# A change to a kernel

A Trainium2 kernel in raw Bass. Each change is traced through the code before it is run; then its result is given, and at the end why.

## The inputs

From the reference program:

~~~python
D_MODEL = 1024
BATCH = 1
SEQ = 256
DEPTH = 2
N_A_LAYERS = DEPTH // 2
N_B_LAYERS = DEPTH - N_A_LAYERS
LRU_WIDTH = D_MODEL * 3 // 2
LRU_BLOCKS = 16
LRU_BLOCK_W = LRU_WIDTH // LRU_BLOCKS
CONV_WIDTH = 4
LRU_C = 8.0
N_Q_HEADS = 16
N_KV_HEADS = 2
GROUP = N_Q_HEADS // N_KV_HEADS
HEAD_DIM = 64
ATT_WIDTH = N_Q_HEADS * HEAD_DIM
WINDOW = 128
BLOCK = 128
EPS = 1e-6
DEPTH_2 = 1
N_HEADS_MOBA = 8
N_HEADS_SB = 8
D_MOBA = N_HEADS_MOBA * HEAD_DIM
D_SB = N_HEADS_SB * HEAD_DIM
MOBA_BLOCK = 256
MOBA_TOP_K = 3
Q_CHUNK = 128
ROPE_THETA = 500000.0
ROPE_DIM = HEAD_DIM // 4
D_FF = 2816
FFN_RES = 0.5
D_IN = 3 * D_MOBA + 3 * D_SB + 2 * D_MODEL
NEG = -1e30
_drawn_inputs = setup_inputs
def setup_inputs(seed=0):
    out = dict(first_inputs(seed))
    for name, value in second_inputs(seed + 1).items():
        if name != "x":
            out[name + "_2"] = value
    return out
def setup_inputs(seed=0):
    import zlib
    import numpy as np
    out = dict(_drawn_inputs(seed))
    spreads = {}
    factors = {'a_norm_g': 5.197,
     'a_gate_r_b': 8.0,
     'a_gate_i_b': 8.0,
     'kv_norm_g': 8.0,
     'k_norm_g': 8.0,
     'b_norm_g': 8.0,
     'q_norm_g': 8.0,
     'sinks': 41.343,
     'ffn1_norm_2': 21.744,
     'mix_norm_2': 21.824,
     'b_gate_2': 200.0,
     'ffn2_norm_2': 23.864}
    for name, (base, spread) in spreads.items():
        noise = np.random.default_rng([zlib.crc32(name.encode()), seed]).standard_normal(out[name].shape)
        drawn = base * np.exp(spread * noise) if base else spread * noise
        out[name] = __import__('jax').numpy.asarray(drawn.astype(out[name].dtype))
    for name, factor in factors.items():
        out[name] = (out[name] * factor).astype(out[name].dtype)
    return out
~~~

## The kernel

This version passes the check below. Parts that the changes do not touch are left out, as marked.

~~~python
from contextlib import ExitStack
import numpy as np
import concourse.bass as bass
from concourse import mybir
F32 = mybir.dt.float32
F32R = mybir.dt.float32r
I32 = mybir.dt.int32
ACT = mybir.ActivationFunctionType
ALU = mybir.AluOpType
AX = mybir.AxisListType
P = 128
T = 256
TB = T // P
D = 1024
KD = D // P
LRU = 1536
LT = LRU // P
# ... lines 18 to 25 left out
FT = DFF // P
EPS = 1e-6
SCALE = HD ** -0.5
FFN_RES = 0.5
# ... lines 30 to 38 left out
HALF = 4 * T
RING = 4
# ... lines 41 to 46 left out
H_RI = [8, 14, 16, 18]
def half_of(chunk):
    return 2 * chunk + 2 * sum(h <= 2 * chunk + 2 * g for g, h in enumerate(H_RI))
SPLIT_BY_DVE = range(24, 30)
CONV_W, CONV_B, BR, BI, LAM = 0, 48, 60, 72, 84
# ... lines 52 to 55 left out
IDENT, TRI, DIST, CMASK, SBMASK, FREQ = 0, 128, 256, 512, 768, 1152
# ... lines 57 to 61 left out
SWA_LO = {2: 11, 3: 12, 7: 13, 10: 14, 12: 15, 15: 16}
LAG = 4
MIX_TURN = {5: 0, 6: 1, 7: 2, 8: 3}
MOBA_FILL = [1] * 12
STICK_FILL = [1, 2, 2, 1, 1, 2, 1, 1, 2, 1, 0, 2, 0]
def fill(counts, first, r):
    return range(first + sum(counts[:r]), first + sum(counts[:r + 1]))
# ... lines 69 to 74 stand in the diff
    c = np.zeros((P, N_CONST), np.float32)
    p = np.arange(P)[:, None]
    j = np.arange(P)[None, :]
    c[:, IDENT:IDENT + P] = p == j
    c[:, TRI:TRI + P] = p >= j
    k = np.arange(T)[None, :]
    dist = P + p - k
# ... lines 82 to 88 left out
def build(nc, I, out):
    ctx = ExitStack()
    with ctx:
        def sb(name, shape, dt=F32):
            return ctx.enter_context(nc.sbuf_tensor(name, shape, dt))
        def sem(name):
            return ctx.enter_context(nc.semaphore(name))
        stage = sb("stage", [P, 2, 2, HALF])
        w_hi = sb("w_hi", [P, RING, HALF], F32R)
        w_lo = sb("w_lo", [P, RING, HALF], F32R)
        gate_st = sb("gate_st", [P, 2, 2, GATE_COLS])
        xres = sb("xres", [P, KD, T])
        a_hi = sb("a_hi", [P, 30, T], F32R)
        a_lo = sb("a_lo", [P, 30, T], F32R)
        arena = sb("arena", [P, 62, T])
        rows_n = sb("rows_n", [KD, P])
        rows_a = sb("rows_a", [ROWS_A, P])
        rows_b = sb("rows_b", [ROWS_B, P])
        par_n = sb("par_n", [P, KD])
        par_a = sb("par_a", [P, ROWS_A])
        par_b = sb("par_b", [P, ROWS_B])
        con = sb("con", [P, N_CONST])
        ones = sb("ones", [P, P])
        eps = sb("eps", [P, 1])
        pos = sb("pos", [P, TB], I32)
        angle = sb("angle", [P, 3, TB * ROT])
        sink = sb("sink", [P, NQ])
        cosine = sb("cosine", [P, TB, 2 * ROT])
        sine = sb("sine", [P, TB, 2 * ROT])
        half_pi = sb("half_pi", [P, 1])
        q_gain = sb("q_gain", [P, 1])
        lam = sb("lam", [P, 8, LT])
        n_ms = sb("n_ms", [P, TB])
# ... lines 122 to 127 stand in the diff
        top = sb("top", [P, 2 * (NQ + NH)])
        ntop = sb("ntop", [P, 2 * (NQ + NH)])
        rsum = sb("rsum", [P, 2 * (NQ + NH)])
        esink = sb("esink", [P, 2 * (NQ + NH)])
        rden = sb("rden", [P, 2 * (NQ + NH)])
        bank = [ctx.enter_context(nc.psum_tensor(f"bank{b}", [P, 512], F32)) for b in range(8)]
        def tiles(t, n=1):
            return arena[:, t:t + n, :].rearrange("p t n -> p (t n)")
        flat = arena[:, :, :].rearrange("p t n -> p (t n)")
        SQ, XNF = 24, 32
        XB, GATE, RR, II, AA = 0, 12, 24, 36, 48
        gate_hi = tiles(AA, 14).rearrange("p (g w n) -> p g w n", g=2, w=2)
        x_in, con_in = sem("x_in"), sem("con_in")
        rows_n_in, rows_a_in, rows_b_in = sem("rows_n_in"), sem("rows_a_in"), sem("rows_b_in")
        pos_in, sink_in, id_in = sem("pos_in"), sem("sink_in"), sem("id_in")
        stage_in = [sem(f"stage_in{q}") for q in range(4)]
        gate_in = [sem("gate_in0"), sem("gate_in1")]
        set_done = sem("set_done")
        hi_done, w_done, ring_free = sem("hi_done"), sem("w_done"), sem("ring_free")
        acc_done, x_ready, sq_ready, ms_ready = sem("acc_done"), sem("x_ready"), sem("sq_ready"), sem("ms_ready")
        std_ready, rstd_ready, rb_ready, rb_sb = sem("std_ready"), sem("rstd_ready"), sem("rb_ready"), sem("rb_sb")
        xn_ready, xh_ready, xl_ready = sem("xn_ready"), sem("xh_ready"), sem("xl_ready")
        par_t, par_ready, lam_e, lam_step, lam_ready = (
            sem(n) for n in ("par_t", "par_ready", "lam_e", "lam_step", "lam_ready"))
        conv_b, conv_s, conv_x, xbh, xbl = sem("conv_b"), sem("conv_s"), sem("conv_x"), sem("xbh"), sem("xbl")
        ri_sig = sem("ri_sig")
        lru_a, lru_t, lru_aa, lru_m, lru_s, lru_bx, lru_b, lru_h, lru_silu = (
            sem(n) for n in ("lru_a", "lru_t", "lru_aa", "lru_m", "lru_s", "lru_bx", "lru_b", "lru_h", "lru_silu"))
        gate_raw, y_f, y_hi, y_lo = sem("gate_raw"), sem("y_f"), sem("y_hi"), sem("y_lo")
        qg_ready = sem("qg_ready")
        hn_inv, hi_dve = sem("hn_inv"), sem("hi_dve")
        v_raw, tok_raw = sem("v_raw"), sem("tok_raw")
        sq_add, sq_sum = sem("sq_add"), sem("sq_sum")
        q_raw, hn_sq, hn_sum, hn_std, hn_tok, hn_turn, hn_done = (
            sem(n) for n in ("q_raw", "hn_sq", "hn_sum", "hn_std", "hn_tok", "hn_turn", "hn_done"))
        bias_ready, s_done, s_max, s_neg, p_exp, den_sum, den_inv, p_norm, t_done, t_out, o_done, o_out = (
            sem(n) for n in ("bias_ready", "s_done", "s_max", "s_neg", "p_exp", "den_sum", "den_inv", "p_norm",
                             "t_done", "t_out", "o_done", "o_out"))
        ff_g, ff_u, m_val = sem("ff_g"), sem("ff_u"), sem("m_val")
        silu_b, yb_f, yb_hi, yb_lo = sem("silu_b"), sem("yb_f"), sem("yb_hi"), sem("yb_lo")
        ff_silu, ff_f, ff_hi, ff_lo = sem("ff_silu"), sem("ff_f"), sem("ff_hi"), sem("ff_lo")
        trig_s, trig_r, trig_abs, trig_ready = sem("trig_s"), sem("trig_r"), sem("trig_abs"), sem("trig_ready")
        m_raw, rope_a, rope_done = sem("m_raw"), sem("rope_a"), sem("rope_done")
        rope_turn, rope_out = sem("rope_turn"), sem("rope_out")
        z_done, z_sb, sb_abs, sb_exp, sb_ln, sp_done, c_done, d_done, w_exp = (
            sem(n) for n in ("z_done", "z_sb", "sb_abs", "sb_exp", "sb_ln", "sp_done", "c_done", "d_done", "w_exp"))
# ... lines 174 to 180 stand in the diff
                    return (gate_st, gate_hi)[g // 2][:, g % 2, n - h, :], gate_in[g // 2], 16 * 2 * len(GATE_PIECES)
            chunk = next(c for c in range(C_END) if half_of(c) == n - n % 2)
            return stage[:, chunk % 2, n % 2, :], stage_in[2 * (chunk % 2) + n % 2], 16 * (chunk // 2 + 1)
        def wide(t3):
            return t3.rearrange("p t n -> p (t n)")
        def score_buf(n):
            return flat[:, 24 * T + n % (LAG + 1) * SC:24 * T + (n % (LAG + 1) + 1) * SC]
# ... lines 188 to 207 left out
        ident = con[:, IDENT:IDENT + P]
        GAINS = [par_n[:, :]] + [par_b[:, g:g + KD] for g in (KV_G, B_G, F1_G, MIX_G, F2_G, FIN_G)]
        block = ctx.enter_context(nc.Block())
        @block.sync
        def _(sp):
            sp.dma_start(ident, I["constants"][:, IDENT:IDENT + P]).then_inc(id_in, 16)
            sp.dma_start(rows_n[:, :], I["a_norm_g"].rearrange("o (k p) -> (o k) p", p=P)).then_inc(rows_n_in, 16)
            xt = I["x"].rearrange("o (b p) d -> p (o b) d", p=P)
            sp.dma_start(tiles(0, 8).rearrange("p (b d) -> p b d", b=TB), xt).then_inc(x_in, 16)
            def load(chunk, src, first=None):
                n = src.shape[1] // 2
                for h in range(2):
                    if first is not None:
                        sp.wait_ge(w_done, first + h)
# ... lines 222 to 243 left out
            def pairs(chunk, wa, wb):
                base = split(chunk - 2)
                with sp.Fori(0, DFF // T) as i:
                    load(chunk, col(wa, i), base + i * 4)
                    load(chunk + 1, col(wb, i), base + 2 + i * 4)
            w_in, w_out = I["a_w_in"][0], I["a_w_out"][0]
# ... lines 250 to 252 left out
            stream(C_KV, 1, lambda j: col(I["w_kv"], j))
            stream(C_Q, 8, lambda j: col(I["b_w_in"][0], j))
            stream(C_BO, 4, lambda j: row(I["b_w_out"][0], j))
            pairs(C_F1, I["ffn1_w_gate_2"][0], I["ffn1_w_up_2"][0])
            stream(C_D1, 11, lambda j: row(I["ffn1_w_down_2"][0], j))
            stream(C_MIX, 20, lambda j: col(I["w_in_2"][0], j))
            stream(C_BR, 2, lambda j: row(I["w_branch_moba_2"][0], j))
            stream(C_BR + 2, 2, lambda j: row(I["w_branch_sb_2"][0], j))
            stream(C_WO, 4, lambda j: row(I["w_out_2"][0], j))
# ... lines 262 to 270 stand in the diff
            pool.memset(ones[:, :], 1.0).then_inc(set_done, 1)
            pool.memset(eps[:, :], EPS).then_inc(set_done, 1)
            pool.memset(half_pi[:, :], float(np.pi / 2)).then_inc(set_done, 1)
            pool.memset(gate_st[:, :, :, :], 0.0).then_inc(set_done, 1)
            pool.memset(tiles(AA, 14), 0.0).then_inc(set_done, 1)
            for pair, place in enumerate((gate_st, gate_hi)):
                pool.wait_ge(set_done, 4 + pair)
                for w, name in enumerate(("a_gate_r_w", "a_gate_i_w")):
                    blocks = I[name][0].rearrange("(g b) i j -> b i g j", b=4)
# ... lines 280 to 282 left out
            for first, name, n in ((F1_G, "ffn1_norm_2", KD), (MIX_G, "mix_norm_2", KD), (F2_G, "ffn2_norm_2", KD),
                                   (B_GATE, "b_gate_2", 2 * KD), (B_G, "b_norm_g", KD)):
                pool.dma_start(rows_b[first:first + n, :], I[name].rearrange("o (k p) -> (o k) p", p=P))\
                    .then_inc(rows_b_in, 16)
            for first, name in ((KV_G, "kv_norm_g"), (FIN_G, "final_norm_2")):
                pool.dma_start(rows_b[first:first + KD, :], I[name].rearrange("(k p) -> k p", p=P))\
                    .then_inc(rows_b_in, 16)
            for h in range(2):
                pool.dma_start(rows_b[K_G:K_G + 1, h * HD:(h + 1) * HD], I["k_norm_g"].rearrange("(o d) -> o d", o=1))\
                    .then_inc(rows_b_in, 16)
                pool.dma_start(rows_b[Q_G:Q_G + 1, h * HD:(h + 1) * HD], I["q_norm_g"]).then_inc(rows_b_in, 16)
            pool.dma_start(con[:, P:N_CONST], I["constants"][:, P:N_CONST]).then_inc(con_in, 16)
            pool.dma_start(pos[:, :], I["positions_2"].rearrange("o (b p) -> p (o b)", p=P),
                           allow_slow_non_contiguous=True).then_inc(pos_in, 16)
            pool.dma_start(sink[:, :], I["sinks"].to_broadcast([P, NQ])).then_inc(sink_in, 16)
# ... lines 298 to 317 left out
            def square_sums(n):
                def square(b):
                    x = wide(xres[:, 2 * b:2 * b + 2, :])
                    pool.wait_ge(x_ready, 4 * n + b + 1)
                    pool.tensor_tensor(tiles(SQ + 2 * b, 2), x, x, ALU.mult).then_inc(sq_ready, 1)
                def plus(a, b, w):
                    pool.tensor_tensor(tiles(SQ + a, w), tiles(SQ + a, w), tiles(SQ + b, w), ALU.add).then_inc(sq_add, 1)
                square(0)
                square(1)
                pool.wait_ge(sq_ready, 4 * n - 2)
# ... lines 328 to 330 left out
                pool.wait_ge(sq_ready, 4 * n)
# ... lines 332 to 335 left out
                pool.tensor_tensor(tiles(SQ), tiles(SQ), tiles(SQ + 1), ALU.add).then_inc(sq_sum, 1)
# ... lines 337 to 345 left out
            pool.wait_ge(hn_done, 1)
            for r in range(-3, NQ + 2):
                if r + 3 < NQ:
                    if r >= 3:
                        pool.wait_ge(s_max, 2 * (r - 2))
                    pool.tensor_scalar(dist_bias(r + 3), con[:, DIST:DIST + T], -SLOPES[r + 3], 1.0, ALU.mult, ALU.mult)\
                        .then_inc(bias_ready, 1)
# ... lines 353 to 366 stand in the diff
            def passes(dst, slot, c, k, start, stop):
                for n, (w, a) in enumerate(SPLIT):
                    mm = pe.matmul(dst, w[:, slot, c:c + P],
                                   a[:, k, :] if isinstance(k, int) else wide(a[:, bass.ds(k, 1), :]),
                                   start=start and n == 0, stop=stop and n == 2, skip_group_check=True)
                return mm
            def by_token(dst, slot, c, n, k, tb, start, stop):
                for i, (w, a) in enumerate(SPLIT):
                    mm = pe.matmul(dst, a[:, k, tb * P:(tb + 1) * P], w[:, slot, c:c + n],
                                   start=start and i == 0, stop=stop and i == 2, skip_group_check=True)
                return mm
            def col_half(chunk, h, b, first_tile=0, normed=None, ready=None, token=False):
                half = half_of(chunk) + h
                pe.wait_ge(w_done, half + 1 if ready is None else ready)
                for kk in range(4):
                    k = 4 * h + kk
                    if normed is not None:
                        pe.wait_ge(xl_ready, KD * normed + k + 1)
                    if token:
                        for tb in range(TB):
                            mm = by_token(bank[b][:, tb * T:(tb + 1) * T], half % RING, kk * T, T,
                                          first_tile + k, tb, k == 0 and tb == 0, k == KD - 1)
                        continue
                    for m in range(2):
                        mm = passes(bank[b][:, m * T:(m + 1) * T], half % RING, kk * T + m * P,
                                    first_tile + k, k == 0 and m == 0, k == KD - 1)
                mm.then_inc(ring_free, 1)
# ... lines 394 to 396 left out
            def row_half(chunk, h, k, acc=(0, 1, 2, 3), first=False, last=None, ready=None, later=None):
                half = half_of(chunk) + h
                pe.wait_ge(w_done, half + 1 if ready is None else ready)
                for m in range(KD):
                    if later is not None and m == KD // 2:
                        pe.wait_ge(*later)
                    mm = passes(bank[acc[m // 2]][:, (m % 2) * T:(m % 2 + 1) * T], half % RING, m * P, k,
                                first and m % 2 == 0, last is not None)
# ... lines 405 to 410 stand in the diff
                    mm = pe.matmul(bank[b][:, tb:tb + 1], tiles(SQ)[:, tb * P:(tb + 1) * P], ones[:, 0:1],
                                   start=True, stop=True)
                mm.then_inc(ms_ready, 1)
            def roots(n, b):
                pe.wait_ge(rstd_ready, n + 1)
                for tb in range(TB):
                    mm = pe.matmul(bank[b][:, tb * P:(tb + 1) * P], n_rstd[:, tb:tb + 1].to_broadcast([P, P]),
                                   ident, start=True, stop=True)
                mm.then_inc(rb_ready, 1)
            pe.wait_ge(id_in, 16)
            pe.wait_ge(rows_n_in, 16)
            pe.transpose(bank[5][:, 0:KD], rows_n[:, :], con[0:KD, IDENT:IDENT + KD]).then_inc(par_t, 1)
            pe.wait_ge(x_in, 16)
            xtok = tiles(0, 8).rearrange("p (b d) -> p b d", b=TB)
            for m in range(KD):
                for tb in range(TB):
                    c = (m % 2) * T + tb * P
                    mm = pe.transpose(bank[m // 2][:, c:c + P], xtok[:, tb, m * P:(m + 1) * P], ident)
                if m % 2:
                    mm.then_inc(acc_done, 1)
                if m == 3:
                    roots(0, 6)
            def gates(g):
                banks = ((0, 1, 2), (3, 6, 7))[g % 2]
                for w in range(2):
                    half = H_RI[g] + w
                    pe.wait_ge(w_done, half + 1)
# ... lines 438 to 444 left out
                    for k, m, c in GATE_TILES:
                        q = 3 * w + m
                        done[m] += 1
                        mm = passes(bank[banks[q // 2]][:, (q % 2) * T:(q % 2 + 1) * T], half % RING, c, 8 + 3 * g + k,
                                    done[m] == 1 and q % 2 == 0, done[m] == (2, 3, 2)[m])
                    mm.then_inc(ring_free, 1)
            for c in range(6):
# ... lines 452 to 456 left out
                if c == 0:
                    pe.wait_ge(rows_a_in, 16 * 5)
                    pe.wait_ge(x_ready, 4)
# ... lines 460 to 482 left out
            def head_turn(n):
# ... lines 484 to 487 left out
                for m in range(2):
                    for tb in range(TB):
                        mm = pe.transpose(bank[6 + n % 2][:, m * T + tb * P:m * T + (tb + 1) * P],
                                          src[:, tb * T + m * P:tb * T + (m + 1) * P], ident)
                mm.then_inc(hn_turn, 1)
# ... lines 493 to 525 left out
            def turn(n):
# ... lines 527 to 530 left out
                for c in range(3):
                    mm = pe.transpose(bank[2 + n % 2][:, c * P:(c + 1) * P], p[:, c * P:(c + 1) * P], ident)
                mm.then_inc(t_done, 1)
# ... lines 534 to 571 left out
            def ffn(n, c_pair, c_down, normed):
                first = n * (FT // 2)
                def pair(j, i=0, normed=None):
                    if j >= 2:
                        pe.wait_ge(ff_u, first + j - 1 + i * 2)
                    for u in range(2):
                        for h in range(2):
                            half = half_of(c_pair) + 4 * j + 2 * u + h
                            col_half(c_pair + u, h, 6 - 2 * (j % 2) + u, normed=normed if u == 0 else None,
                                     ready=half + 1 + i * 8)
                            if j == 0 and (u, h) == (1, 1):
                                mean_squares(2 * n + 2, 2)
                            if j == 1 and (u, h) == (0, 0):
                                roots(2 * n + 2, 3)
                pair(0, normed=normed)
                pair(1)
                pair(2)
# ... lines 589 to 594 stand in the diff
                        row_half(c_down + c, h, 8 + 2 * c + h, first=c == 0 and h == 0)
                base = half_of(c_down)
                with pe.Fori(0, 4) as i:
                    for c in range(2):
                        pe.wait_ge(ff_lo, i * 2 + (first + c + 3))
                        for h in range(2):
                            row_half(c_down + c, h, i * 4 + (12 + 2 * c + h), ready=i * 4 + (base + 5 + 2 * c + h))
                pe.wait_ge(ff_lo, first + 11)
                row_half(c_down + 10, 0, 8 + 20)
                row_half(c_down + 10, 1, 8 + 21, last=acc_done)
# ... lines 605 to 616 left out
            for j in range(12):
# ... lines 618 to 622 left out
                if j in MIX_TURN:
# ... lines 624 to 627 left out
                    for t in range(2):
                        for tb in range(TB):
                            mm = pe.transpose(bank[6][:, t * T + tb * P:t * T + (tb + 1) * P],
                                              mix_tok(n)[:, tb * T + t * P:tb * T + (t + 1) * P], ident)
                    mm.then_inc(rope_turn, 1)
# ... lines 633 to 651 left out
            for r in range(NH + 5):
# ... lines 653 to 672 left out
                if r >= 5:
# ... lines 674 to 677 left out
                    values(h, 6 + h // 4, [v[:, tb * 512 + h * HD:tb * 512 + (h + 1) * HD] for tb in range(TB)], stick_z(h))
# ... lines 679 to 681 left out
            for c in range(2):
                for h in range(2):
                    row_half(C_BR + c, h, 8 + 2 * c + h, first=c == 0 and h == 0, last=br_done if c and h else None)
            pe.wait_ge(m_raw, 16)
            pe.wait_ge(ym_lo, 4)
            for c in range(2):
                for h in range(2):
                    row_half(C_BR + 2 + c, h, 12 + 2 * c + h, acc=(4, 5, 6, 7), first=c == 0 and h == 0,
                             last=br_done if c and h else None)
            pe.wait_ge(mg_a, 4)
            for c in range(4):
                for h in range(2):
                    pe.wait_ge(mg_lo, sum(t <= 2 * c + h for t, _ in MERGED))
# ... lines 695 to 715 stand in the diff
                return nc.scalar.activation(out_, in_, func, **kw)
            def hi(n, i=0, step=0):
                if n >= half_of(C_END) or n in SPLIT_BY_DVE:
                    return
                src, landed, count = source(n)
                act.wait_ge(landed, count + i * (16 * step // 4))
# ... lines 722 to 734 stand in the diff
            def norm(n, half, sets):
                act.preload_act_table(ACT.Sqrt)
                for h in range(3):
                    hi(half + h)
                for b in range(4):
                    act.wait_ge(x_ready, 4 * n + b + 1)
                    for k in (2 * b, 2 * b + 1):
                        gained_hi(*sets[0], k)
                hi(half + 3)
                for s, dst in sets[1:]:
                    for k in range(KD):
                        gained_hi(s, dst, k)
            act.preload_act_table(ACT.Sqrt)
            act.wait_ge(rows_n_in, 16)
            for first, name, n in ((CONV_B, "a_conv_b", LT), (BR, "a_gate_r_b", LT), (BI, "a_gate_i_b", LT),
                                   (LAM, "a_lambda", LT)):
                act.dma_start(rows_a[first:first + n, :], I[name].rearrange("o (k p) -> (o k) p", p=P))\
                    .then_inc(rows_a_in, 16)
            act.dma_start(rows_a[CONV_W:CONV_W + CONV * LT, :],
                          I["a_conv_w"].rearrange("o c (k p) -> (o c k) p", p=P)).then_inc(rows_a_in, 16)
            act.wait_ge(set_done, 3)
            act.wait_ge(x_in, 16)
            f(tiles(SQ, 4), tiles(0, 4), ACT.Square, accum_out=n_ms[:, 0:1]).then_inc(ms_ready, 1)
            act.wait_ge(ms_ready, 2)
            f(n_std[:, :], n_ms[:, :], ACT.Sqrt, scale=1.0 / D, bias=eps[:, 0:1]).then_inc(std_ready, 1)
            def normalised_hi(k):
                act.wait_ge(xn_ready, k + 1)
                f(a_hi[:, k, :], tiles(XNF + k), ACT.Copy).then_inc(xh_ready, 1)
            def input_out(b):
                f(wide(xres[:, 2 * b:2 * b + 2, :]), bank[b][:, :], ACT.Copy).then_inc(x_ready, 1)
# ... lines 765 to 774 left out
            def xb_hi(c):
                act.wait_ge(conv_x, 2 * c + 2)
                f(wide(a_hi[:, 8 + 2 * c:10 + 2 * c, :]), tiles(XB + 2 * c, 2), ACT.Copy).then_inc(xbh, 1)
            x_end = {half_of(c) + 1: c for c in range(6)}
            gate_end = {H_RI[g] + 1: g for g in range(LG)}
            for n in range(half_of(C_G)):
                if n - 1 in x_end:
                    xb_hi(x_end[n - 1])
                if n == 7:
                    f(lam[:, 0, :], par_a[:, LAM:LAM + LT], ACT.Abs).then_inc(lam_e, 1)
                    act.wait_ge(lam_e, 1)
                    f(lam[:, 1, :], lam[:, 0, :], ACT.Exp, scale=-1.0).then_inc(lam_e, 1)
                if n not in x_end:
                    hi(n + 4)
                act.wait_ge(ring_free, n + 1)
                if n in x_end:
# ... lines 791 to 793 left out
                    for m in range(2):
                        t = 2 * c + m
                        f(tiles(XB + t), bank[4 + c % 2][:, m * T:(m + 1) * T], ACT.Identity,
                          scale=par_a[:, CONV_W + 3 * LT + t:CONV_W + 3 * LT + t + 1],
                          bias=par_a[:, CONV_B + t:CONV_B + t + 1]).then_inc(conv_b, 1)
                    hi(n + 4)
                if n in gate_end:
                    g = gate_end[n]
                    for q in range(6):
                        w, t = q // 3, 3 * g + q % 3
                        b = bank[((0, 1, 2), (3, 6, 7))[g % 2][q // 2]]
                        y = f(tiles((RR, II)[w] + t), b[:, (q % 2) * T:(q % 2 + 1) * T], ACT.Sigmoid,
                              bias=par_a[:, (BR, BI)[w] + t:(BR, BI)[w] + t + 1])
# ... lines 807 to 818 left out
            def lru_root(g):
                act.wait_ge(lru_m, g + 1)
                f(tiles(RR + 3 * g, 3), tiles(RR + 3 * g, 3), ACT.Sqrt, scale=-1.0).then_inc(lru_s, 1)
# ... lines 822 to 830 left out
            def silu(c):
# ... lines 832 to 834 left out
                else:
                    act.wait_ge(ring_free, 22 + 2 * c)
                    f(tiles(GATE + 2 * c, 2), bank[4 + c % 2][:, :], ACT.Silu).then_inc(lru_silu, 1)
            def y_up(g):
                act.wait_ge(y_f, g + 1)
                f(wide(a_hi[:, 8 + 3 * g:11 + 3 * g, :]), tiles(XB + 3 * g, 3), ACT.Copy).then_inc(y_hi, 1)
# ... lines 841 to 858 left out
            def tok_out(n):
                act.wait_ge(ring_free, half_of(C_KV) + 2 + 2 * n)
# ... lines 861 to 863 left out
                for tb in range(TB):
                    y = f(by_tok(n)[:, tb * w:(tb + 1) * w], bank[swa_bank(n)][:, tb * T:tb * T + w], ACT.Identity,
                          scale=n_rstd[:, tb:tb + 1])
# ... lines 867 to 870 left out
                f(tok_sq(n), by_tok(n), ACT.Square).then_inc(hn_sq, 1)
# ... lines 872 to 875 left out
            def head_out(n):
                act.wait_ge(hn_turn, n + 1)
                f(tiles(41, 2) if n == 0 else tiles(2 * n - 2, 2), bank[6 + n % 2][:, :], ACT.Identity,
                  scale=par_b[:, K_G:K_G + 1] if n == 0 else q_gain[:, 0:1]).then_inc(hn_done, 1)
            act.wait_ge(qg_ready, 1)
            def swa_slot(j):
                if j == 3:
                    root(1)
                if j == 4:
                    act.wait_ge(rstd_ready, 2)
# ... lines 886 to 897 left out
            def softmax_exp(n, sinks=None):
# ... lines 899 to 901 left out
                e = f(s[:, P:SC], s[:, P:SC], ACT.Exp, bias=ntop[:, 2 * n + 1:2 * n + 2],
                      accum_out=rsum[:, 2 * n + 1:2 * n + 2])
# ... lines 904 to 912 left out
            def out_hi(c):
                act.wait_ge(yb_f, c + 1)
                f(wide(a_hi[:, 8 + 2 * c:10 + 2 * c, :]), tiles(16 + 2 * c, 2), ACT.Copy).then_inc(yb_hi, 1)
# ... lines 916 to 944 left out
            def ffn(n, c_pair, c_down):
                first, base = n * (FT // 2), half_of(c_pair) + 4
                def pair(j, i=0):
# ... lines 948 to 954 left out
                    act.wait_ge(ff_g, first + j + 1 + i * 2)
# ... lines 956 to 960 left out
                    act.wait_ge(ff_f, first + j + 1 + i * 2)
# ... lines 962 to 968 left out
                if n == 0:
                    act.wait_ge(trig_r, 1)
                    r, r_abs = (angle[:, i, :].rearrange("p (b n) -> p b n", b=TB) for i in (1, 2))
                    f(sine[:, :, 0:ROT], r, ACT.Sin, scale=-1.0).then_inc(trig_abs, 1)
# ... lines 973 to 986 left out
            def mix_values(c):
                act.wait_ge(ring_free, half_of(C_MIX) + 2 * c + 2)
                for tb in range(TB):
                    at = (16 if c < 6 else 20) * T + tb * 512 + (c % 2) * T
                    v = f(flat[:, at:at + T], bank[4 + c % 2][:, tb * T:(tb + 1) * T], ACT.Identity,
                          scale=n_rstd[:, tb:tb + 1])
                v.then_inc(m_val, 1)
            def branch_hi(b):
                act.wait_ge(o_done, NQ + 4 * b + 4)
                f(wide(a_hi[:, 8 + 2 * b:10 + 2 * b, :]), bank[6 + b % 2][:, :], ACT.Copy).then_inc(ym_hi, 1)
            H_M = half_of(C_MIX)
            def mix_slot(j):
                if j == 3:
                    root(3)
                if j in MIX_TURN:
                    n = MIX_TURN[j]
                    act.wait_ge(rope_turn, n + 1)
                    f(tiles(2 * n, 2), bank[6][:, :], ACT.Copy, scale=SCALE if n < 2 else 1.0).then_inc(rope_out, 1)
# ... lines 1005 to 1022 left out
            for r in range(NH + 5):
                if r < NH:
# ... lines 1025 to 1029 left out
                    f(stick_ln(r), stick_ln(r), ACT.Exp, scale=-1.0).then_inc(sb_exp, 1)
                    act.wait_ge(sb_exp, r + 1)
                    f(stick_ln(r), stick_ln(r), ACT.Ln, bias=ones[:, 0:1]).then_inc(sb_ln, 1)
# ... lines 1033 to 1044 left out
            H_B = half_of(C_BR)
            for m in range(2 * KD):
                f(tiles(32 + m), tiles(32 + m), ACT.Sigmoid, bias=par_b[:, B_GATE + m:B_GATE + m + 1]).then_inc(g_sig, 1)
# ... lines 1048 to 1051 left out
            for i, (t, n) in enumerate(MERGED):
                act.wait_ge(mg_f, i + 1)
                f(wide(a_hi[:, 16 + t:16 + t + n, :]), tiles(t, n), ACT.Copy).then_inc(mg_hi, 1)
                if i == 2:
                    hi(H_B + 10)
                    hi(H_B + 11)
                if i == 3:
                    hi(H_B + 12)
            for h in range(13, 16):
                hi(H_B + h)
# ... lines 1062 to 1073 stand in the diff
                if n >= half_of(C_END):
                    return
                src, landed, count = source(n)
                w = src.shape[-1]
                if n in SPLIT_BY_DVE:
                    dve.wait_ge(landed, count)
                    dve.wait_ge(ring_free, n - RING + 1)
                    dve.tensor_copy(w_hi[:, n % RING, 0:w], src).then_inc(hi_dve, 1)
# ... lines 1082 to 1084 left out
                dve.tensor_tensor(w_lo[:, n % RING, 0:w], src, w_hi[:, n % RING, 0:w].bitcast(F32), ALU.subtract)\
                    .then_inc(w_done, 1)
            def low(dst, src, n):
                return dve.tensor_tensor(dst_lo(dst, n), src, dst_hi(dst, n).bitcast(F32), ALU.subtract)
            def dst_lo(t, n):
                return wide(a_lo[:, t:t + n, :])
            def dst_hi(t, n):
                return wide(a_hi[:, t:t + n, :])
            NEXT = [0, C_KV, C_F1, C_MIX, C_F2, C_END]
            def add(n, b, scale=1.0):
                if b == 3:
                    dve.wait_ge(ring_free, half_of(NEXT[n]))
                else:
                    dve.wait_ge(acc_done, 3 * n + b + 2)
                x, acc = wide(xres[:, 2 * b:2 * b + 2, :]), bank[(0, 1, 4, 5)[b] if n == 2 else b]
                dve.scalar_tensor_tensor(x, acc[:, :], scale, x, ALU.mult, ALU.add).then_inc(x_ready, 1)
# ... lines 1101 to 1103 left out
            def root_inv(n):
                dve.wait_ge(std_ready, n + 1)
                dve.reciprocal(n_rstd[:, :], n_std[:, :]).then_inc(rstd_ready, 1)
            def gained_lo(s, dst, k):
                dve.wait_ge(xh_ready, KD * s + k + 1)
                dve.scalar_tensor_tensor(a_lo[:, dst + k, :], xres[:, k, :], GAINS[s][:, k:k + 1],
                                         a_hi[:, dst + k, :].bitcast(F32), ALU.mult, ALU.subtract).then_inc(xl_ready, 1)
# ... lines 1111 to 1129 left out
            def rooted(t, b, scale=1.0):
                y = tiles(t, 2).rearrange("p (t n) -> p t n", t=2)
                x = bank[b][:, :].rearrange("p (t n) -> p t n", t=2)
                by = spread[:, :].unsqueeze(1).to_broadcast([P, 2, T])
                if scale == 1.0:
                    return dve.tensor_tensor(y, x, by, ALU.mult)
                return dve.scalar_tensor_tensor(y, x, scale, by, ALU.mult, ALU.mult)
            dve.wait_ge(x_in, 16)
            dve.tensor_tensor_reduce(tiles(SQ + 4, 4), tiles(4, 4), tiles(4, 4), 1.0, 0.0, ALU.mult, ALU.add,
                                     accum_out=n_ms[:, 1:2]).then_inc(ms_ready, 1)
            dve.wait_ge(par_t, 1)
            dve.tensor_copy(par_n[:, :], bank[5][:, 0:KD]).then_inc(par_ready, 1)
            root_inv(0)
            def normalised(k):
                dve.wait_ge(acc_done, k // 2 + 1)
                dve.scalar_tensor_tensor(tiles(XNF + k), bank[k // 2][:, (k % 2) * T:(k % 2 + 1) * T], GAINS[0][:, k:k + 1],
                                         spread[:, :], ALU.mult, ALU.mult).then_inc(xn_ready, 1)
            def normalised_lo(k):
                dve.wait_ge(xh_ready, k + 1)
                low(k, tiles(XNF + k), 1).then_inc(xl_ready, 1)
# ... lines 1150 to 1213 left out
            def lru_square(g):
# ... lines 1215 to 1217 left out
                dve.scalar_tensor_tensor(r, tiles(XB + 3 * g, 3), 1.0, r, ALU.add, ALU.mult).then_inc(lru_m, 1)
# ... lines 1219 to 1225 left out
            def gate_out(c):
                dve.wait_ge(ring_free, 22 + 2 * c)
# ... lines 1228 to 1278 left out
            def head_scaled(n):
                dve.wait_ge(hn_std, n + 1)
                c = head_cols(n)
                dve.reciprocal(head_inv[:, c], head_std[:, c]).then_inc(hn_inv, 1)
# ... lines 1283 to 1291 left out
            def swa_out(s):
                dve.wait_ge(ring_free, half_of(C_KV) + 2 + 2 * s)
                rooted(2 * s - 2, swa_bank(s)).then_inc(q_raw, 1)
            dve.wait_ge(qg_ready, 1)
            def swa_slot(j):
                if j == 3:
                    root_inv(1)
                if j == 4:
                    dve.wait_ge(rstd_ready, 2)
                    roots_out(1)
                    dve.wait_ge(tok_raw, 1)
                    for tb in range(TB):
                        dve.tensor_scalar(tiles(44)[:, tb * P:(tb + 1) * P], bank[4][:, tb * T + P:(tb + 1) * T],
                                          n_rstd[:, tb:tb + 1], 1.0, ALU.mult, ALU.mult).then_inc(v_raw, 1)
# ... lines 1306 to 1316 left out
            def masked_max(n, bias, floor):
# ... lines 1318 to 1321 left out
                for q, (c, w) in enumerate(((0, P), (P, T))):
                    dve.tensor_tensor_reduce(s[:, c:c + w], ps[:, c:c + w], bias[:, T - w:T], 1.0, floor, ALU.add, ALU.max,
                                             accum_out=top[:, 2 * n + q:2 * n + q + 1]).then_inc(s_max, 1)
# ... lines 1325 to 1327 left out
            def inverse_sum(n, sinks):
# ... lines 1329 to 1331 left out
                if sinks:
                    dve.tensor_tensor(esink[:, c], esink[:, c], rsum[:, c], ALU.add).then_inc(den_sum, 1)
                    dve.wait_ge(den_sum, n + 1)
                    total = esink
                dve.reciprocal(rden[:, c], total[:, c]).then_inc(den_inv, 1)
# ... lines 1337 to 1376 left out
            def angles():
# ... lines 1378 to 1388 left out
                step(dve.tensor_scalar(t, r, 1.0 / TWO_PI, ROUND, ALU.mult, ALU.add))
                step(dve.tensor_scalar(turns, t, -ROUND, 1.0, ALU.add, ALU.mult))
                for part in TURN_PARTS:
                    step(dve.scalar_tensor_tensor(r, turns, -part, r, ALU.mult, ALU.add))
                dve.tensor_scalar(r, r, -PI_LOW, PI_LOW, ALU.max, ALU.min).then_inc(trig_r, 1)
            def ffn(n, c_pair, c_down):
                first, base = n * (FT // 2), half_of(c_pair) + 4
                def pair(j, i=0):
# ... lines 1397 to 1399 left out
                    if j == 0:
                        lo(base + 2)
                        root_inv(2 * n + 2)
                        lo(base + 3)
                        roots_out(2 * n + 2)
                    dve.wait_ge(ring_free, base + 4 * j - 2 + i * 8)
                    rooted(40 + 2 * (j % 2), 6 - 2 * (j % 2)).then_inc(ff_g, 1)
# ... lines 1407 to 1413 stand in the diff
                    if j:
                        lo(base + 4 * j + 3, i, 8)
                    dve.wait_ge(ff_hi, first + j + 1 + i * 2)
                    if j < 3:
                        low(8 + 2 * j, hid, 2).then_inc(ff_lo, 1)
                    else:
                        at = bass.ds(i * 4 + (8 + 2 * j), 2)
                        dve.tensor_tensor(wide(a_lo[:, at, :]), hid, wide(a_hi[:, at, :]).bitcast(F32), ALU.subtract)\
                            .then_inc(ff_lo, 1)
# ... lines 1423 to 1429 left out
                base_d = half_of(c_down) + 4
# ... lines 1431 to 1437 left out
            def rope(n):
# ... lines 1439 to 1450 left out
                dve.tensor_tensor(x[:, :, :, 0:2 * ROT], one, two, ALU.add).then_inc(rope_done, 1)
# ... lines 1452 to 1455 left out
            def mix_out(c):
                dve.wait_ge(ring_free, H_M + 2 * c + 2)
                if c >= 4:
                    rooted(2 * c - 4 if c < 10 else 2 * c + 8, mix_bank(c), SCALE if c in (6, 7) else 1.0).then_inc(m_raw, 1)
# ... lines 1460 to 1466 left out
            def mix_slot(j):
# ... lines 1468 to 1470 left out
                if j == 4:
                    dve.wait_ge(rstd_ready, 4)
# ... lines 1473 to 1530 left out
            for b in range(4):
                if b < 3:
                    dve.wait_ge(br_done, b + 1)
                else:
                    dve.wait_ge(ring_free, H_B + 4)
# ... lines 1536 to 1539 left out
            def other(i):
# ... lines 1541 to 1543 left out
                else:
                    dve.wait_ge(ring_free, H_B + 8)
                dve.wait_ge(g_sig, KD + t + n)
# ... lines 1547 to 1549 left out
            def merged(i):
# ... lines 1551 to 1553 left out
                dve.tensor_tensor(tiles(t, n), tiles(32 + t, n), tiles(40 + t, n), ALU.add).then_inc(mg_f, 1)
# ... lines 1555 to 1570 left out
            lo(H_B + 11)
            merged_lo(3)
            other(4)
            merged(4)
            lo(H_B + 12)
            merged_lo(4)
            for h in range(13, 16):
# ... lines 1578 to 1591 stand in the diff
        "b_gate_2", "w_branch_moba_2", "w_branch_sb_2", "w_out_2", "ffn2_norm_2", "ffn2_w_gate_2", "ffn2_w_up_2",
        "ffn2_w_down_2", "final_norm_2"]
def kernel(**inputs):
    import concourse.bacc as _bacc
    from concourse import mybir as _mybir
    from concourse.bass_utils import run_bass_kernel_spmd as _run
    nc = _bacc.Bacc("TRN2", target_bir_lowering=False, num_devices=1)
# ... lines 1599 to 1603 left out
    out = nc.dram_tensor("out", (1, T, D), _mybir.dt.float32, kind="ExternalOutput").ap()
# ... lines 1605 to 1607 left out
~~~

## The check

Each version is built for the chip and then run in the instruction-level simulator with its race detector on. The run must end, and the outputs must be finite and agree with the reference within bounds. A version can fail by a data race, a semaphore race, a deadlock, NaN or inf, wrong values, a read of memory that it has not written, or a refusal by the build. The simulator fills memory that was never written with NaN and refuses most reads of bytes that still belong to an earlier tile.

## Change 1, to the kernel above

~~~diff
--- before.py
+++ after.py
@@ -69,6 +69,7 @@
 def swa_bank(s):
     return 0 if s == 2 else 4 + s % 2
 MERGED = [(0, 1), (1, 1), (2, 2), (4, 2), (6, 2)]
+TOKEN_BANKS = [(0, 0), (0, 1), (1, 0), (1, 1)]
 def mix_bank(c):
     return 7 if c == 2 else 4 + c % 2
 def constants():
@@ -122,6 +123,8 @@
         n_std = sb("n_std", [P, TB])
         n_rstd = sb("n_rstd", [P, TB])
         spread = sb("spread", [P, T])
+        fin_gain = sb("fin_gain", [P, D])
+        fin_ms, fin_ba = sb("fin_ms", [P, 4]), sb("fin_ba", [P, TB])
         head_sq = sb("head_sq", [P, 5 * 8])
         head_std = sb("head_std", [P, 5 * 8])
         head_inv = sb("head_inv", [P, 5 * 8])
@@ -174,7 +177,9 @@
         ym_hi, ym_lo, g_sig = sem("ym_hi"), sem("ym_lo"), sem("g_sig")
         br_done, mg_a, mg_b, mg_f, mg_hi, mg_lo = (
             sem(n) for n in ("br_done", "mg_a", "mg_b", "mg_f", "mg_hi", "mg_lo"))
-        fin_t, fin_a, fin_d, out_done = sem("fin_t"), sem("fin_a"), sem("fin_d"), sem("out_done")
+        fin_acc, fin_sq, fin_g, fin_bias, fin_std, fin_inv = (
+            sem(n) for n in ("fin_acc", "fin_sq", "fin_g", "fin_bias", "fin_std", "fin_inv"))
+        fin_gain_in, fin_a, fin_d, out_done = sem("fin_gain_in"), sem("fin_a"), sem("fin_d"), sem("out_done")
         def source(n):
             for g, h in enumerate(H_RI):
                 if n in (h, h + 1):
@@ -262,9 +267,9 @@
             pairs(C_F2, I["ffn2_w_gate_2"][0], I["ffn2_w_up_2"][0])
             stream(C_D2, 11, lambda j: row(I["ffn2_w_down_2"][0], j))
             o = out.rearrange("o (b p) (h n) -> (o b) h p n", p=P, h=2)
-            for q, (half, b) in enumerate([(0, 0), (0, 1), (1, 0), (1, 1)]):
+            for q in range(4):
                 sp.wait_ge((fin_a, fin_d)[q % 2], q // 2 + 1)
-                sp.dma_start(o[b, half], tiles(8 + 2 * q, 2)).then_inc(out_done, 16)
+                sp.dma_start(o[q // 2, q % 2], tiles(8 + 2 * q, 2)).then_inc(out_done, 16)
             sp.wait_ge(out_done, 64)
         @block.gpsimd
         def _(pool):
@@ -353,14 +358,12 @@
                 if r >= 2:
                     normalise(r - 2)
             square_sums(2)
+            pool.dma_start(fin_gain[:, :], I["final_norm_2"].rearrange("(o d) -> o d", o=1).to_broadcast([P, D]))\
+                .then_inc(fin_gain_in, 16)
             square_sums(3)
             for h in range(NH):
                 normalise(NQ + h)
             square_sums(4)
-            for k in range(KD):
-                pool.wait_ge(x_ready, 21 + k // 2)
-                pool.tensor_scalar(tiles(XNF + k), xres[:, k, :], GAINS[6][:, k:k + 1], 1.0, ALU.mult, ALU.mult)\
-                    .then_inc(xn_ready, 1)
         @block.tensor
         def _(pe):
             SPLIT = ((w_hi, a_hi), (w_hi, a_lo), (w_lo, a_hi))
@@ -405,6 +408,34 @@
                     if last is not None and m in (1, 3, 5):
                         mm.then_inc(last, 1)
                 mm.then_inc(ring_free, 1)
+            def token_bank(tb, h):
+                return bank[2 * tb + h]
+            def row_by_token(half, k, tb, h):
+                slot, t, c = half % RING, slice(tb * P, (tb + 1) * P), slice(h * 512, (h + 1) * 512)
+                for w, a in ((w_hi, a_lo), (w_lo, a_hi), (w_hi, a_hi)):
+                    mm = pe.matmul(token_bank(tb, h)[:, :], a[:, k, t], w[:, slot, c], start=False, stop=w is w_hi and a is a_hi,
+                                   skip_group_check=True)
+                return mm
+            def down_by_token(c_down, first):
+                pe.wait_ge(x_ready, 20)
+                for tb, h in TOKEN_BANKS:
+                    for q in range(4):
+                        pe.matmul(token_bank(tb, h)[:, q * P:(q + 1) * P], xres[:, 4 * h + q, tb * P:(tb + 1) * P], ident,
+                                  is_transpose=True, start=q == 0, stop=False, skip_group_check=True)
+                for c in range(10):
+                    pe.wait_ge(ff_lo, first + c + 1)
+                    for r in range(2):
+                        half = half_of(c_down + c) + r
+                        pe.wait_ge(w_done, half + 1)
+                        for tb, h in TOKEN_BANKS:
+                            mm = row_by_token(half, 8 + 2 * c + r, tb, h)
+                        mm.then_inc(ring_free, 1)
+                pe.wait_ge(ff_lo, first + 11)
+                half = half_of(c_down + 10)
+                pe.wait_ge(w_done, half + 2)
+                for tb, h in TOKEN_BANKS:
+                    row_by_token(half, 28, tb, h)
+                    row_by_token(half + 1, 29, tb, h).then_inc(fin_acc, 1)
             def mean_squares(n, b):
                 pe.wait_ge(sq_sum, n)
                 for tb in range(TB):
@@ -589,6 +620,9 @@
                 with pe.Fori(0, (FT // 2 - 3) // 2) as i:
                     pair(3, i)
                     pair(4, i)
+                if n == 1:
+                    down_by_token(c_down, first)
+                    return
                 for c in range(2):
                     pe.wait_ge(ff_lo, first + c + 1)
                     for h in range(2):
@@ -695,21 +729,6 @@
                     row_half(C_WO + c, h, 16 + 2 * c + h, first=c == 0 and h == 0,
                              last=acc_done if c == 3 and h == 1 else None)
             ffn(1, C_F2, C_D2, normed=5)
-            for b in range(4):
-                pe.wait_ge(sq_ready, 16 + b + 1)
-                for k in (2 * b, 2 * b + 1):
-                    for tb in range(TB):
-                        mm = pe.matmul(bank[0][:, tb:tb + 1], tiles(SQ + k)[:, tb * P:(tb + 1) * P], ones[:, 0:1],
-                                       start=k == 0 and tb == 0, stop=k == KD - 1, skip_group_check=True)
-            mm.then_inc(ms_ready, 1)
-            for k in range(KD):
-                pe.wait_ge(xn_ready, KD + k + 1)
-                for tb in range(TB):
-                    c = (k % 4) * P
-                    mm = pe.transpose(bank[4 + (k // 4) * 2 + tb][:, c:c + P], tiles(XNF + k)[:, tb * P:(tb + 1) * P],
-                                      ident)
-                    if k % 4 == 3:
-                        mm.then_inc(fin_t, 1)
         @block.scalar
         def _(act):
             def f(out_, in_, func, **kw):
@@ -722,13 +741,9 @@
                 if n >= RING:
                     act.wait_ge(ring_free, n - RING + 1 + i * step)
                 f(w_hi[:, n % RING, 0:src.shape[-1]], src, ACT.Copy).then_inc(hi_done, 1)
-            def squares(n):
-                for b in range(4):
-                    act.wait_ge(x_ready, 4 * n + b + 1)
-                    f(tiles(SQ + 2 * b, 2), wide(xres[:, 2 * b:2 * b + 2, :]), ACT.Square).then_inc(sq_ready, 1)
             def root(n):
                 act.wait_ge(ms_ready, TB + n)
-                f(n_std[:, :], bank[0 if n == 5 else 2][:, 0:TB], ACT.Sqrt, scale=1.0 / D, bias=eps[:, 0:1])\
+                f(n_std[:, :], bank[2][:, 0:TB], ACT.Sqrt, scale=1.0 / D, bias=eps[:, 0:1])\
                     .then_inc(std_ready, 1)
             def gained_hi(s, dst, k):
                 f(a_hi[:, dst + k, :], xres[:, k, :], ACT.Identity, scale=GAINS[s][:, k:k + 1]).then_inc(xh_ready, 1)
@@ -1062,12 +1077,27 @@
             norm(4, half_of(C_F2), [(5, 0)])
             ffn(1, C_F2, C_D2)
             act.preload_act_table(ACT.Sqrt)
-            squares(5)
-            root(5)
-            act.wait_ge(rstd_ready, 6)
-            for q in (0, 2):
-                act.wait_ge(fin_t, q + 1)
-                f(tiles(8 + 2 * q, 2), bank[4 + q][:, :], ACT.Identity, scale=n_rstd[:, 0:1]).then_inc(fin_a, 1)
+            def final_square(q):
+                act.wait_ge(fin_acc, q + 1)
+                f(tiles(16 + 2 * q, 2), bank[q][:, :], ACT.Square, accum_out=fin_ms[:, q:q + 1]).then_inc(fin_sq, 1)
+            def final_root(tb):
+                act.wait_ge(fin_sq, 2 * tb + 2)
+                act.wait_ge(fin_bias, tb + 1)
+                f(n_std[:, tb:tb + 1], fin_ms[:, 2 * tb + 1:2 * tb + 2], ACT.Sqrt, scale=1.0 / D, bias=fin_ba[:, tb:tb + 1])\
+                    .then_inc(fin_std, 1)
+            def final_scaled(tb):
+                act.wait_ge(fin_inv, tb + 1)
+                act.wait_ge(fin_g, 2 * tb + 1)
+                y = tiles(8 + 4 * tb, 2)
+                f(y, y, ACT.Identity, scale=n_rstd[:, tb:tb + 1]).then_inc(fin_a, 1)
+            final_square(0)
+            final_square(1)
+            final_root(0)
+            final_square(2)
+            final_scaled(0)
+            final_square(3)
+            final_root(1)
+            final_scaled(1)
         @block.vector
         def _(dve):
             def lo(n, i=0, step=0):
@@ -1407,7 +1437,7 @@
                     if j:
                         lo(base + 4 * j + 2, i, 8)
                     dve.wait_ge(ring_free, base + 4 * j + i * 8)
-                    rooted(36 + 2 * (j % 2), 7 - 2 * (j % 2)).then_inc(ff_u, 1)
+                    rooted(36 + 2 * (j % 2), 7 - 2 * (j % 2), FFN_RES if n == 1 else 1.0).then_inc(ff_u, 1)
                     dve.wait_ge(ff_silu, first + j + 1 + i * 2)
                     dve.wait_ge(ff_u, first + j + 1 + i * 2)
                     dve.tensor_tensor(hid, gate, up, ALU.mult).then_inc(ff_f, 1)
@@ -1578,14 +1608,27 @@
                 lo(H_B + h)
             norm(4, 1.0, half_of(C_F2), [(5, 0)])
             ffn(1, C_F2, C_D2)
-            for b in range(4):
-                add(5, b, FFN_RES)
-            root_inv(5)
-            dve.wait_ge(rstd_ready, 6)
-            for q in (1, 3):
-                dve.wait_ge(fin_t, q + 1)
-                dve.tensor_scalar(tiles(8 + 2 * q, 2), bank[4 + q][:, :], n_rstd[:, 1:2], 1.0, ALU.mult, ALU.mult)\
-                    .then_inc(fin_d, 1)
+            def final_gained(q):
+                dve.wait_ge(fin_sq, q + 1)
+                dve.tensor_tensor(tiles(8 + 2 * q, 2), bank[q][:, :], fin_gain[:, (q % 2) * 512:(q % 2 + 1) * 512], ALU.mult)\
+                    .then_inc(fin_g, 1)
+            def final_bias(tb):
+                dve.wait_ge(fin_sq, 2 * tb + 1)
+                dve.tensor_scalar(fin_ba[:, tb:tb + 1], fin_ms[:, 2 * tb:2 * tb + 1], 1.0 / D, EPS, ALU.mult, ALU.add)\
+                    .then_inc(fin_bias, 1)
+            def final_out(tb):
+                dve.wait_ge(fin_std, tb + 1)
+                dve.reciprocal(n_rstd[:, tb:tb + 1], n_std[:, tb:tb + 1]).then_inc(fin_inv, 1)
+                dve.wait_ge(fin_inv, tb + 1)
+                dve.wait_ge(fin_g, 2 * tb + 2)
+                y = tiles(10 + 4 * tb, 2)
+                dve.tensor_scalar(y, y, n_rstd[:, tb:tb + 1], 1.0, ALU.mult, ALU.mult).then_inc(fin_d, 1)
+            dve.wait_ge(fin_gain_in, 16)
+            for tb in range(TB):
+                final_bias(tb)
+                final_gained(2 * tb)
+                final_gained(2 * tb + 1)
+                final_out(tb)
 _INS = ["x", "a_norm_g", "a_w_in", "a_conv_w", "a_conv_b", "a_gate_r_w", "a_gate_r_b", "a_gate_i_w", "a_gate_i_b",
         "a_lambda", "a_w_out", "kv_norm_g", "w_kv", "k_norm_g", "b_norm_g", "b_w_in", "q_norm_g", "sinks", "b_w_out",
         "positions_2", "ffn1_norm_2", "ffn1_w_gate_2", "ffn1_w_up_2", "ffn1_w_down_2", "mix_norm_2", "w_in_2",
~~~

### Trace

1. Hunks in order.
- TOKEN_BANKS lists (tb, h).
- SBUF gains fin_gain [P, 1024], fin_ms [P, 4] and fin_ba [P, 2].
- fin_t gives way to fin_acc, fin_sq, fin_g, fin_bias, fin_std, fin_inv and fin_gain_in.
- The SP store loop uses o[q // 2, q % 2].
- Pool loads fin_gain and loses the xn_ready tail.
- PE gains down_by_token on banks 0 to 3, `ffn` returns early for n == 1, and the final mean squares and transposes go.
- ACT loses `squares`; `root` is fixed to bank 2; the tail is rewritten with scratch tiles 16 to 23.
- DVE scales `up` by FFN_RES for n == 1; add(5) and root_inv(5) go; the tail is rewritten.

2. Space, in bytes per partition. stage, w_hi and w_lo take 16384 each. gate_st takes 14336, since gate_hi has the same shape in 14 tiles. xres takes 8192, a_hi and a_lo 30720 each, arena 63488: together 196608. The row tensors take 1536, par_* about 704, con about 4672, ones 512. eps, pos, half_pi, q_gain and n_* take about 224 padded. angle, sink, cosine and sine take 512, lam 384, spread 1024, head_* 480, top and its four fellows 960. The old sum is about 207616. The new tensors add 4096 + 64, giving about 211776. The Trainium skill's SBUF page gives about 208 KiB usable, or 212992. It fits with roughly 1.2 KiB spare, provided the left-out lines allocate nothing more; the printed allocations run unbroken up to the banks.

3. The seed. `pe.wait_ge(x_ready, 20)`: the input gives 4 and add(1) to add(4) give 4 each, so xres is final and the reads of banks 0 to 3 by add(4) are over. Does bank 2 or 3 still have a reader from mean_squares(4, 2) or roots(4, 3)? pair(2) waits `ff_u` >= first + 1. DVE posts that after roots_out and a rooted that uses spread, and roots(4) itself needed rstd from root(4). Both reads are closed.

4. Written bits. For each bank, q = 0 has start=True and clears the bank; q = 1 to 3 have start=False and find clear bits, so they overwrite. The PSUM page says an fp32 transpose sets the bits on its outputs (only 1- and 2-byte ones behave otherwise). xres and ident are both F32. The later matmuls all have start=False and cover 512 columns, so they add onto x. stop=True recurs at each third pass; the same page says last_mm acts as flag 0, and skip_group_check is set. The seed survives.

5. Geometry. The transpose puts xres[:, 4h+q, tokens of tb] at columns q*128 of bank 2tb+h: token rows, features h*512+q*128 onward. row_by_token has lhsT a[:, k, t] of [128, 128] and rhs w[:, slot, h*512:(h+1)*512], so its output is [128, 512] fp32, exactly one bank. Both match. The three split products are the same ones in another order.

6. Down loop. c = 0: ff_lo >= first+1, halves base and base+1, a index 8 and 9. c = 5: ff_lo first+6, half base+10, k = 18; the old Fori at i = 1, c = 1 gives first+6 and 12+4+2 = 18. c = 9: ff_lo first+10, k = 26, 27. The tail uses ff_lo first+11, w_done half+2, k = 28, 29. All agree with the old loop.

7. Ring. Each of the first 20 halves posts one ring_free after its last bank; the final two post none. Does anything starve? The last split n = END-1 waits for ring_free END-4, and PE reaches END-2 without it. The only printed wait for END was add(5, 3), which is removed. PE waiting for w_done half+2 before the tail is therefore reachable.

8. Scale. The result wanted is x + 0.5·down(silu(gate)·up). `rooted(36 + ..., FFN_RES if n == 1 else 1.0)` halves `up` for the second feed-forward only, and no add(5) applies it again. Its scalar_tensor_tensor has one PSUM input, which the PSUM page allows.

9. Tail handshake. PE posts fin_acc per bank in order 0, 1, 2, 3, on the last matmul of that bank. ACT square(0) and square(1) give fin_sq 1 and 2. DVE bias(0) and gained(0) need fin_sq 1, gained(1) needs 2. ACT root(0) needs fin_sq 2 and fin_bias 1, then posts fin_std 1. DVE out(0) posts fin_inv 1. ACT square(2) needs only fin_acc 3; scaled(0) needs fin_inv 1 and fin_g 1. DVE bias(1) needs fin_sq 3, already issued before scaled(0). ACT square(3) gives 4; root(1) needs fin_sq 4 and fin_bias 2; out(1) needs fin_std 2; scaled(1) needs fin_inv 2 and fin_g 3. No cycle appears.

10. Bank conflict in the tail: could ACT and DVE read one bank together? gained(q) waits fin_sq q+1, posted after ACT's read of bank q. PE writes only later banks, because fin_acc q+1 follows its last write to bank q. Separate banks at every moment.

11. Arithmetic: fin_ba = ms[2tb]/D + EPS, and std = sqrt(ms[2tb+1]/D + fin_ba), the whole mean square. final_gained multiplies by fin_gain[(q % 2)*512 ...], and the row scale is n_rstd[:, tb]. The fin_ms columns are written by accum_out before the fin_sq that releases each reader. n_std and n_rstd of norm 4 were consumed before spread existed, long before the tail.

12. Arena. Do tiles 16 to 23 or 8 to 15 have late users? The feed-forward's printed scratch is 36 to 43 and Pool's squares are 24 to 31; any earlier use in the mixer precedes the norm that leads to fin_acc. Stores: q even waits fin_a q//2+1 for tiles 8 and 12, q odd fin_d for 10 and 14, and o[q//2, q%2] matches bank 2tb+h.

13. fin_gain is written only by the Pool DMA, a [1, 1024] source broadcast to 128 rows, and `dve.wait_ge(fin_gain_in, 16)` precedes the first read. Removed Pool, PE and ACT blocks leave no printed waiter on fin_t, sq_ready 17 and above, or xn_ready above KD.

14. Weighing: no fault was met. The riskiest access is accumulation onto the transposed residual, closed by start=q==0 with the fp32 transpose setting its bits; the thin SBUF margin is next. The forecast is a pass.

Verdict before the run: it passes the check (chance of passing: 85 in 100).

### Result

The version passed the check. It also gave the right result on a Trainium2 chip.

## Why change 1 passed

A near version failed with a data race:

~~~text
PsumBankConflict: PSUM bank conflict (core 0): Activation READ(bank0) and the earlier DVE READ(bank0) both use PSUM bank 0, partitions 0-31, and nothing orders them: the earlier instruction is DVE instruction #808 and engine Activation is only synchronized with DVE instructions through #807.
Prior Instruction I-9108 : DVE TensorTensor wait:S[fin_acc]>=1 out=[dt.float32@arena_set+2048:[[15872, 128], [1, 512]]] in=[dt.float32@bank0_set:[[512, 128], [1, 512]], dt.float32@fin_gain_set:[[1024, 128], [1, 512]]] op=AluOpType.mult  update:S[fin_g]++1
[cut]
~~~

From that version to this one:

~~~diff
--- before.py
+++ after.py
@@ -1610,5 +1610,5 @@
             ffn(1, C_F2, C_D2)
             def final_gained(q):
-                dve.wait_ge(fin_acc, q + 1)
+                dve.wait_ge(fin_sq, q + 1)
                 dve.tensor_tensor(tiles(8 + 2 * q, 2), bank[q][:, :], fin_gain[:, (q % 2) * 512:(q % 2 + 1) * 512], ALU.mult)\
                     .then_inc(fin_g, 1)
@@ -1626,6 +1626,6 @@
             dve.wait_ge(fin_gain_in, 16)
             for tb in range(TB):
+                final_bias(tb)
                 final_gained(2 * tb)
-                final_bias(tb)
                 final_gained(2 * tb + 1)
                 final_out(tb)
~~~

The easiest place to break is the last read of each output bank, since two engines read the same bank: ACT in `final_square(q)` and DVE in `final_gained(q)`. Both become possible as soon as PE posts `fin_acc`. The line that keeps them apart is `dve.wait_ge(fin_sq, q + 1)`, because `fin_sq` is posted by ACT's `final_square` on that bank. DVE reads bank q only after ACT has finished it, while ACT is at most working on later banks.

The near version had `dve.wait_ge(fin_acc, q + 1)`, the same signal ACT waits for. Its message names the pair: DVE TensorTensor I-9108 with `wait:S[fin_acc]>=1`, and an Activation read of bank0, with nothing ordering them. The rule, from the message and the PSUM page, is that two engines may not touch one bank and quadrant together, two reads included. The page measures ACT-read with DVE-read colliding on trn2 with error and wrong data; no chip run of this near version is shown.

Moving `final_bias(tb)` ahead would by itself shield bank 0, since it waits `fin_sq`, but `final_gained(2 * tb + 1)` would still have needed only `fin_acc`.

The residual seed also holds: the fp32 transpose sets the bits that the later start=False matmuls add onto.

The trace in hindsight. The forecast was right. Step 10 decided it: `gained(q)` waits `fin_sq` q+1, posted after ACT's read of bank q, which is exactly what the near version lacked. The trace ranked the transposed seed as riskiest; step 4's reading of the written bits stands with the correct result on the chip. Step 2 rested on left-out sizes (`ROWS_B`, `N_CONST`) and step 12 on left-out mixer and feed-forward lines; the pass settles that the tensors fit and, for the simulator, that the reused tiles 8 to 23 do not race. Step 7's ring count recounts: 20 of the last 22 halves post `ring_free`, and the last split needs END-4.

To carry over. When a change makes two engines read the same PSUM bank and quadrant after one producer's signal, check that the second reader is ordered after the first, as here by a wait for the first reader's own semaphore, because two reads also conflict.
